# A change to a kernel

A Trainium2 kernel in Tile. Each change is traced through the code before it is run; then its result is given, and at the end why.

## The inputs

From the reference program:

~~~python
D_MODEL = 1024
BATCH = 1
SEQ = 1024
DEPTH = 1
CHUNK = 64
N_MIXERS = 2
EXPAND = 2
D_INNER = EXPAND * D_MODEL
SC_WIDTH = 3
SSD_HEAD_DIM = 64
SSD_HEADS = D_INNER // SSD_HEAD_DIM
SSD_GROUPS = 8
SSD_HPG = SSD_HEADS // SSD_GROUPS
SSD_STATE = 128
SSD_CONV = 4
SSD_XBC = D_INNER + 2 * SSD_GROUPS * SSD_STATE
SSD_IN = D_INNER + SSD_XBC + SSD_HEADS
N_SC_LAYERS = (DEPTH + N_MIXERS - 1) // N_MIXERS
N_SSD_LAYERS = DEPTH // N_MIXERS
EPS = 1e-6
kernel_name = "hybrid_shortconv_ssd_sandwich"
_drawn_inputs = setup_inputs
def setup_inputs(seed: int = 0) -> dict:
    key = jax.random.key(seed)
    ks = jax.random.split(key, 16)
    f32 = jnp.float32
    x = jax.random.normal(ks[0], (BATCH, SEQ, D_MODEL), f32)
    pre_norm = 1.0 + 0.02 * jax.random.normal(ks[1], (DEPTH, D_MODEL), f32)
    post_norm = 1.0 + 0.02 * jax.random.normal(ks[2], (DEPTH, D_MODEL), f32)
    sc_w_in = jax.random.normal(ks[3], (N_SC_LAYERS, D_MODEL, 4 * D_INNER), f32) * D_MODEL ** -0.5
    sc_conv_w = jax.random.normal(ks[4], (N_SC_LAYERS, SC_WIDTH, D_INNER), f32) * SC_WIDTH ** -0.5
    sc_w_out = jax.random.normal(ks[5], (N_SC_LAYERS, D_INNER, D_MODEL), f32) * D_INNER ** -0.5
    ssd_w_in = jax.random.normal(ks[6], (N_SSD_LAYERS, D_MODEL, SSD_IN), f32) * D_MODEL ** -0.5
    ssd_conv_w = jax.random.normal(ks[7], (N_SSD_LAYERS, SSD_CONV, SSD_XBC), f32) * SSD_CONV ** -0.5
    ssd_conv_b = 0.01 * jax.random.normal(ks[8], (N_SSD_LAYERS, SSD_XBC), f32)
    dt0 = jnp.exp(jax.random.uniform(ks[9], (N_SSD_LAYERS, SSD_HEADS), f32,
                                     math.log(1e-3), math.log(1e-1)))
    ssd_dt_bias = dt0 + jnp.log(-jnp.expm1(-dt0))
    ssd_a_log = jnp.log(jax.random.uniform(ks[10], (N_SSD_LAYERS, SSD_HEADS), f32, 1.0, 16.0))
    ssd_d_skip = 1.0 + 0.1 * jax.random.normal(ks[11], (N_SSD_LAYERS, SSD_HEADS), f32)
    ssd_norm = 1.0 + 0.02 * jax.random.normal(ks[12], (N_SSD_LAYERS, D_INNER), f32)
    ssd_w_out = jax.random.normal(ks[13], (N_SSD_LAYERS, D_INNER, D_MODEL), f32) * D_INNER ** -0.5
    return {"x": x, "pre_norm": pre_norm, "post_norm": post_norm,
            "sc_w_in": sc_w_in, "sc_conv_w": sc_conv_w, "sc_w_out": sc_w_out,
            "ssd_w_in": ssd_w_in, "ssd_conv_w": ssd_conv_w, "ssd_conv_b": ssd_conv_b,
            "ssd_dt_bias": ssd_dt_bias, "ssd_a_log": ssd_a_log, "ssd_d_skip": ssd_d_skip,
            "ssd_norm": ssd_norm, "ssd_w_out": ssd_w_out}
def setup_inputs(seed=0):
    import zlib
    import numpy as np
    out = dict(_drawn_inputs(seed))
    spreads = {}
    factors = {}
    for name, (base, spread) in spreads.items():
        noise = np.random.default_rng([zlib.crc32(name.encode()), seed]).standard_normal(out[name].shape)
        drawn = base * np.exp(spread * noise) if base else spread * noise
        out[name] = __import__('jax').numpy.asarray(drawn.astype(out[name].dtype))
    for name, factor in factors.items():
        out[name] = (out[name] * factor).astype(out[name].dtype)
    return out
~~~

## The kernel

This version passes the check below. Parts that the changes do not touch are left out, as marked.

~~~python
import heapq
from contextlib import ExitStack
import numpy as np
import concourse.bass as bass
import concourse.tile as tile
from concourse import mybir
from concourse.masks import make_identity
from concourse._compat import with_exitstack
F32 = mybir.dt.float32
F32R = mybir.dt.float32r
BF16 = mybir.dt.bfloat16
AF = mybir.ActivationFunctionType
ALU = mybir.AluOpType
EPS = 1e-6
WARM = 14
PAGES = 32
# ... lines 17 to 22 stand in the diff
    5, 6, 31, 29, 30, 28, 23, 0, 10, 11, 27, 26, 7, 4, 29, 31, 15, 16, 13, 3, 21, 22, 1, 20, 26, 27, 25, 30, 4, 7,
)
PLAN = {
# ... lines 26 to 42 left out
    "boost": {
# ... lines 44 to 77 left out
        5448: 1.19, 5450: -0.03, 5505: -0.12, 5571: 1.09, 5572: -1.26, 5601: 0.19, 5611: 0.27, 5679: -0.21,
        5749: -0.7, 5760: -1.44, 5769: 0.06, 5848: 0.14, 5925: -0.34, 5937: -1.08, 5990: -0.34, 6034: -0.07,
        6035: 2.55, 6087: 1.04, 6179: -0.46, 6188: -0.35, 6189: 1.07, 6228: -0.69, 6330: 0.39, 6433: -0.09,
# ... lines 81 to 87 stand in the diff
        self.tile, self.steps, self.ids, self.dtype = tile, steps, ids, dtype
    @property
    def shape(self):
        return (self.tile.parts, *self.ids.shape[1:])
    def _with(self, step, ids, dtype=None):
        return View(self.tile, self.steps + (step,), ids, dtype or self.dtype)
    def __getitem__(self, at):
        at = at if isinstance(at, tuple) else (at,)
        return self._with(("__getitem__", (at,), {}), self.ids[(slice(None), *at[1:])])
    def bitcast(self, dtype):
        ids = self.ids
        if dtype == BF16:
            ids = np.repeat(ids, 2, axis=-1)
        return self._with(("bitcast", (dtype,), {}), ids, dtype)
# ... lines 102 to 105 left out
    def rearrange(self, pattern, **sizes):
# ... lines 107 to 128 left out
        ids = self.ids.reshape([size[s] for s in flat_left])
        ids = ids.transpose([flat_left.index(s) for g in groups(right) for s in g])
        ids = ids.reshape([int(np.prod([size[s] for s in g])) for g in groups(right)])
        return self._with(("rearrange", (pattern,), sizes), ids)
    def real(self):
        out = self.tile.get()
        for name, args, kw in self.steps:
            if name == "__getitem__":
                at = args[0]
# ... lines 138 to 141 left out
class Tile(View):
    __slots__ = ("pool", "args", "kw", "made", "parts", "writes", "reads", "left", "space", "key", "read", "summed", "n", "slot")
    def __init__(self, pool, shape, dtype, kw):
        ids = np.arange(int(np.prod(shape[1:]))).reshape(1, *shape[1:])
        super().__init__(self, (), ids, dtype)
        self.pool, self.args, self.kw, self.made, self.parts = pool, (shape, dtype), kw, None, shape[0]
        self.writes, self.reads, self.left, self.read, self.summed = [], [], 0, False, False
        self.space, self.key = pool.space, (pool, kw["tag"])
        pool.plan.made += 1
        self.n = pool.plan.made
        self.slot = None
    def get(self):
        if self.made is None:
            kw = self.kw
            if kw["tag"] == "pg":
                kw = dict(kw, tag=f"pg{self.slot}", bufs=1)
            self.made = self.pool.pool.tile(list(self.args[0]), self.args[1], **kw)
        return self.made
class Pool:
    def __init__(self, plan, pool, bufs, space):
        self.plan, self.pool, self.bufs, self.space, self.gate, self.users = plan, pool, bufs, space, None, []
    def tile(self, shape, dtype, **kw):
        t = Tile(self, list(shape), dtype, kw)
        self.plan.room.setdefault(t.key, kw.get("bufs", self.bufs))
        if not self.plan.recording:
            if kw["tag"] == "pg":
                t.slot = self.plan.slots.pop(0)
            t.get()
            self.plan.taken.setdefault(t.key, []).append(t)
        return t
class Op:
    __slots__ = ("lock", "order", "base", "move", "others", "lead", "est", "engine", "name", "args", "kw", "n", "needs", "feeds", "dur", "lat", "waits", "late", "tiles", "news", "start", "ideal", "pos", "soft")
U_LAYOUT = (
    ((0, 3, 4), 320),
# ... lines 176 to 188 stand in the diff
            if n == 0:
# ... lines 190 to 196 stand in the diff
        self.low, self.pool = low, pool
    def tile(self, shape, dtype, tag, **kw):
        pool = self.low if int(tag[2:]) in LOW_PAGES else self.pool
        return pool.tile(shape, dtype, tag=tag, **kw)
class Engine:
    def __init__(self, plan, engine, name):
        self.plan, self.engine, self.name = plan, engine, name
    def __getattr__(self, name):
        return lambda *args, **kw: self.plan.call(self.engine, self.name, name, args, kw)
class Plan:
    ISSUE = {"sync": 0.3, "gpsimd": 1.2, "scalar": 0.1}
    def __init__(self, nc):
        self.nc, self.recording, self.ops, self.room, self.taken, self.made = nc, False, [], {}, {}, 0
        self.slots = list(HEAD_SLOTS)
        for name in ("tensor", "vector", "scalar", "gpsimd", "sync"):
            setattr(self, name, Engine(self, getattr(nc, name), name))
    def pool(self, pool, bufs, space="sbuf"):
        return Pool(self, pool, bufs, space)
    def swap(self, close, gone, make, bufs):
        new = Pool(self, None, bufs, "sbuf")
        op = Op()
        op.engine, op.name, op.n, op.needs, op.feeds, op.news, op.tiles = "none", None, len(self.ops), set(gone.users), [], [], set()
# ... lines 219 to 225 left out
        op.args, op.kw = turn, None
        self.ops.append(op)
        new.gate = op.n
        return new
    @staticmethod
    def plain(a):
        return a.real() if isinstance(a, View) else a
    def call(self, engine, where, name, args, kw):
        if not self.recording:
            getattr(engine, name)(*(self.plain(a) for a in args), **{k: self.plain(a) for k, a in kw.items()})
            return
        op = Op()
        op.engine, op.name, op.args, op.kw, op.n = where, (engine, name), args, kw, len(self.ops)
        outs = [a for a in args[:1] if isinstance(a, View)] + [kw[k] for k in ("accum_out",) if k in kw]
        ins = [a for a in args[1:] if isinstance(a, View)]
        ins += [a for k, a in kw.items() if isinstance(a, View) and k != "accum_out"]
        op.needs, op.feeds, op.news, op.lock, op.move = set(), [], [], False, 0.0
        op.tiles = {v.tile for v in outs + ins}
        for v in ins:
            lo, hi = int(v.ids.min()), int(v.ids.max())
            op.needs.update(o for a, b, o in v.tile.writes if a <= hi and b >= lo)
            v.tile.reads.append((lo, hi, op.n))
            v.tile.read = True
        for v in outs:
            lo, hi = int(v.ids.min()), int(v.ids.max())
            t = v.tile
            if t.made is None and not t.writes:
                op.news.append(t)
            t.summed |= where == "tensor"
            for past in (t.writes, t.reads):
                op.needs.update(o for a, b, o in past if a <= hi and b >= lo)
                past[:] = [x for x in past if not (lo <= x[0] and x[1] <= hi)]
# ... lines 258 to 264 left out
        psum = any(v.tile.space == "psum" for v in outs + ins)
# ... lines 266 to 290 left out
        self.recording, self.clock = True, 0.0
# ... lines 292 to 295 left out
        ops = self.ops
# ... lines 297 to 314 left out
        ops = self.ops
# ... lines 316 to 334 left out
                if op.tiles and not op.news and all(t.space == "dram" for t in op.tiles):
# ... lines 336 to 362 left out
    def arrange(self, p):
        ops = self.ops
# ... lines 365 to 370 left out
        slots = self.slots = [n for n in range(PAGES) if n not in held]
        todo = {e: [] for e in ("none", "tensor", "vector", "scalar", "gpsimd", "sync")}
        for op in ops:
            op.waits = len(op.needs)
# ... lines 375 to 407 left out
        def pick(e):
# ... lines 409 to 413 left out
            for k in range(len(q) - 1, -1, -1):
# ... lines 415 to 427 left out
                if first is None:
                    first = op
                    held = own[0] == "gpsimd" or "gpsimd" in wait
# ... lines 431 to 435 left out
        def take():
# ... lines 437 to 439 left out
            if op.late - p["take"] > t - self.shift or own[0] == "gpsimd" or "gpsimd" in wait:
# ... lines 441 to 446 left out
        own, wait = [None, None], {}
# ... lines 448 to 455 left out
        def pass_on(e):
            own[1] = None
            if own[0] is None and other[e] in wait:
                grant(other[e], wait.pop(other[e]), True)
        def turn(what):
# ... lines 461 to 477 left out
            elif other[e] in wait:
                grant(other[e], wait.pop(other[e]), True)
# ... lines 480 to 487 left out
        while left:
# ... lines 489 to 529 left out
            if not events:
                stuck = [(e, q[-1].name and q[-1].name[1], q[-1].waits, [x.kw["name"] for x in q[-1].news], q[-1].late) for e, q in todo.items() if q]
                live = sorted({x.kw["name"] for op in order for x in op.tiles if x.left and x.key[1] == "pg"})
                nxt = min((op.late - op.lead + self.shift for e, q in todo.items() if e not in ("tensor", "none") for op in q if op.waits == 0 and room(op)), default=None)
# ... lines 534 to 546 left out
            while events and events[0][0] <= t + 1e-9:
# ... lines 548 to 553 left out
                for o in op.feeds:
                    ops[o].waits -= 1
# ... lines 556 to 579 left out
        self.recording = False
# ... lines 581 to 585 left out
        self.ops = []
# ... lines 587 to 597 left out
):
    nc = plan = Plan(tc.nc)
    P = 128
    _, L, D = x.shape
    CI = w_out.shape[1]
    NT = L // P
    NK = D // P
    NC = CI // P
    HB = 512
    NE = D // HB
    TAPS = conv_w.shape[1]
    KH = NK // 2
    TH = NT // 2
# ... lines 611 to 617 left out
    small = plan.pool(ctx.enter_context(tc.tile_pool(name="small", bufs=2)), 2)
# ... lines 619 to 621 left out
    psum = plan.pool(ctx.enter_context(tc.tile_pool(name="psum", bufs=8, space=bass.MemoryType.PSUM)), 8, "psum")
    dram = plan.pool(ctx.enter_context(tc.tile_pool(name="dram", bufs=1, space=bass.MemoryType.DRAM)), 1, "dram")
    ctx.enter_context(tc.manual_schedule())
    def bank(name):
        return psum.tile([P, HB], F32, tag="bank", name=name)
    def page(name, dtype=F32, shape=(HB,)):
        return pages.tile([P, *shape], dtype, tag="pg", name=name, bufs=PAGES)
    def flat(t):
        return t.rearrange("p a b -> p (a b)")
# ... lines 631 to 636 left out
    TK = {"d": 0, "e": 1, "g": 2, "c": 3}
    y_d = dram.tile([P, NC, L], F32, tag="y_d", name="y_d")
    s_d = dram.tile([P, 4, CH, HB], F32, tag="s_d", name="s_d")
    t_d = dram.tile([P, 4, CH, HB], F32, tag="t_d", name="t_d")
    CQ = CH // 2
    tb_d = dram.tile([P, 2, 2, CQ, HB], F32, tag="tb_d", name="tb_d")
# ... lines 643 to 648 stand in the diff
        if also is None:
            nc.vector.tensor_scalar(ve, ss, more, None, op0=ALU.add)
        elif more is not EPS:
            nc.vector.tensor_scalar(ve, ss, more, also, op0=ALU.add, op1=ALU.add)
# ... lines 653 to 667 left out
    raws, sums, wt = {}, {}, {}
# ... lines 669 to 679 left out
    def block(p, n, k):
        return flat(raws[p, n, k])
    def add_s(p, kinds):
        if p >= len(PAIRS):
            return
        for i in kinds:
            if i == "d":
                t = block(p, 1, 0)
                nc.gpsimd.tensor_sub(t, block(p, 0, 0), t)
            else:
                t = page(f"s{i}_{p}")
                if i == "e":
                    nc.gpsimd.tensor_add(t, block(p, 1, 0), block(p, 1, 1))
                elif i == "c":
                    nc.gpsimd.tensor_sub(t, sums[p, "e"], block(p, 0, 0))
                else:
                    nc.gpsimd.tensor_sub(t, block(p, 0, 1), sums[p, "c"])
            sums[p, i] = t
    def split(src, hi, lo):
        nc.scalar.copy(hi, src)
        nc.vector.tensor_sub(lo, src, hi.bitcast(F32))
    def source(p, i):
        return block(p, *BLOCK[i]) if i in BLOCK else sums[p, i]
# ... lines 703 to 716 stand in the diff
        nc.scalar.copy(b, src)
# ... lines 718 to 727 stand in the diff
            split_high(p, i)
            split_low(p, i)
    ORDER = "abcedfg"
    UH, UL = {}, {}
    def new_u(i):
        u = up.tile([P, 2, KH, HB], F32R, tag="u", name=f"u_{i}")
        UH[i], UL[i] = u[:, 0], u[:, 1]
    for i in ORDER[:-1]:
        new_u(i)
    banks = {}
    FIRST = {(0, "d"): (32, 8), (1, "a"): (32, 8)}
    def walk(a, first=None):
        h, n = first or (a.shape[-1] // 16, 4)
        return a.rearrange("p (h c n) -> p c h n", h=h, n=n)
    def first_walk(p, i, k):
        if k or p // 2 < 2:
            return None
        return FIRST.get((p % 2, i))
    def product(p, i, ks=None):
        w = wt[p, i]
        which = {"b": "y", "e": "v", "f": "v"}.get(i, "x")
        first = i in "abe"
        if first and (p, which) not in banks:
            banks[p, which] = bank(f"p{which}_{p}")
        ps = banks[p, which]
        for k in range(KH) if ks is None else ks:
            hi, lo = (h[:, k * P : (k + 1) * P] for h in w)
            last = k == KH - 1
            one = first_walk(p, i, k)
            nc.tensor.matmul(walk(ps, one), lo, walk(UH[i][:, k], one), start=first and k == 0, stop=False, skip_group_check=True)
            nc.tensor.matmul(walk(ps), hi, walk(UL[i][:, k]), start=False, stop=False, skip_group_check=True)
            nc.tensor.matmul(walk(ps), hi, walk(UH[i][:, k]), start=False, stop=last, skip_group_check=True)
    sn, cvs = {}, {}
    def snap(p, i):
        t = page(f"sn{i}_{p}")
        nc.scalar.copy(t, banks[p, "v" if i == "e" else "x"])
        sn[p, i] = t
# ... lines 765 to 767 left out
    def after(p, i):
        c = p // 2
        x_, v_ = banks[p, "x"], banks.get((p, "v"))
        if i in "ace":
            snap(p, i)
        if i == "b":
            t = sn[p, "a"]
            nc.vector.tensor_add(t, banks[p, "y"], t)
        elif i == "d":
            t = sn[p, "e"]
            nc.vector.tensor_add(t, x_, t)
            if p % 2 and DEEP <= c < DEEP_F:
                for j in range(1, TAPS):
                    conv_tap(c, j)
            elif p == len(PAIRS) - 1 or p % 2 and by_seven("f", c) and not by_seven("g", c):
                conv_tap(c, TAPS - 1)
            if p % 2 and not late_conv(c):
                nc.gpsimd.tensor_mul(t, t, cvs[c][:, HB:])
        elif i == "f":
            t = sn[p, "c"]
            nc.vector.tensor_add(t, v_, t)
            if p % 2 and DEEP <= c < DEEP_F:
                return
            if p % 2:
                nc.scalar.activation(t, t, AF.Silu)
                nc.gpsimd.tensor_mul(cvs[c][:, HB:], t, sn[p, "e"])
            else:
                nc.gpsimd.tensor_mul(gpad[:, TAPS - 1 + HB :], t, sn[p, "e"])
        elif i == "g":
            if p % 2:
                last_muls(c)
            elif c < DEEP:
                start_conv(c)
    def last_muls(c):
        cv, x_ = cvs[c][:, :HB], banks[2 * c + 1, "x"]
        nc.vector.tensor_mul(cv, x_, cv)
        nc.vector.tensor_mul(cv, cv, sn[2 * c + 1, "a"])
        if not late_conv(c):
            y_done(c, cvs.pop(c))
    def late_conv(c):
        return by_seven("g", c) and c < NC - 1
    def gate(c):
        nc.vector.tensor_mul(gpad[:, TAPS - 1 : TAPS - 1 + HB], banks[2 * c, "x"], sn[2 * c, "a"])
    def start_conv(c, beside=lambda: None):
# ... lines 812 to 817 left out
    def fetch_s(c):
        if c >= CH:
            ts = [page(f"s{e}_{c}") for e in (0, 1)]
            for e in (0, 1):
                nc.sync.dma_start(ts[e], y_d[:, c - CH, e * HB : (e + 1) * HB])
            far_y[c] = ts
# ... lines 824 to 862 left out
    def sums_plan(at):
        for (n, h), p in at.items():
            js = slice(h * CQ, (h + 1) * CQ)
            far = slice(CH + h * CQ, CH + (h + 1) * CQ)
            to = {i: t_d[:, TK[i], js] for i in "degc"}
            part = lambda rows, e: wov[:, rows, e * HB : (e + 1) * HB]
            src, more = {"e": (part(js, 0), part(js, 1)), "d": (part(js, 1), part(far, 1)),
                         "c": (to["e"], part(far, 1)), "g": (to["c"], part(far, 0))}[n]
            for b in range(CQ):
                SUM_AT.setdefault(max(p - 1, 2), []).append((to[n][:, b : b + 1], src[:, b : b + 1], False))
            for k in (0, 1):
                ks = slice(k * CQ // 2, (k + 1) * CQ // 2)
                SUM_AT.setdefault(p + k, []).append((to[n][:, ks], more[:, ks], True))
    def out_sums(p):
        for to, src, more in SUM_AT.get(p, ()):
# ... lines 878 to 889 left out
    hp = plan.pool(head.enter_context(tc.tile_pool(name="head", bufs=1, reuse_waits="tile")), 1)
    xa = hp.tile([P, TH, D], F32, tag="xa", name="xa")
    bt = flat(xa).rearrange("p (q k l) -> p q k l", q=2, k=KH)
    xb = up.tile([P, TH, D], F32, tag="u", name="xb")
# ... lines 894 to 905 left out
    behind = small.tile([P, 1], F32, tag="behind", name="behind", bufs=1)
# ... lines 907 to 910 left out
        for _ in range(n):
# ... lines 912 to 916 left out
        out, src = flat(UL["e"][:, :2])[:, c0:], xs[t][:, c0:]
        to = sq[:, t : t + 1] if to is None else to
# ... lines 919 to 924 left out
        src = xs[t][:, k * P : (k + 1) * P]
# ... lines 926 to 928 left out
    def by_tile(a):
        return a.rearrange("p (t l) -> p t l", t=TH)
# ... lines 931 to 943 left out
    def plain(p, n, half, part, kks=range(4), first=None, last=None):
# ... lines 945 to 947 left out
        ps, w = banks[p, n, half], plain_w[p, n, part]
        first = part == 0 if first is None else first
        last = part == 1 if last is None else last
        for j, kk in enumerate(kks):
# ... lines 952 to 959 left out
        sn[p, n] = t
# ... lines 961 to 965 left out
    deep = {}
# ... lines 967 to 989 left out
        part = xs[t] if t < TH - 1 else xs[t][:, : KH * P]
# ... lines 991 to 1005 left out
        i, kk = "ab"[k // KH], k % KH
# ... lines 1007 to 1061 left out
    def second(kk):
        t1, t2 = col(kk), col(kk + KH)
# ... lines 1064 to 1066 left out
        deep["f", kk] = page(f"deepf{kk}")
        nc.scalar.activation(deep["f", kk], p22, AF.Copy, scale=g2)
        nc.vector.scalar_tensor_tensor(t1, by_tile(p12), g1, by_tile(bt[:, 0, kk]), op0=ALU.mult, op1=ALU.subtract)
# ... lines 1070 to 1075 stand in the diff
            plain(0, n, 1, part, [kk], first=part == 1 and kk == 0, last=part == 0 and kk == KH - 1)
    product(1, "b", (0, 1))
    turn2(0)
# ... lines 1079 to 1096 left out
    for kk in (2, 3):
        for part in (1, 0):
# ... lines 1099 to 1104 left out
    def t_split(i, src):
        for j in range(2):
            hi, lo = (halves(u[i], j) for u in (UH, UL))
# ... lines 1108 to 1138 left out
    tmp = plan.pool(mixed.enter_context(tc.tile_pool(name="tmp", bufs=1, reuse_waits="tile")), 1)
    gpad = tmp.tile([P, TAPS - 1 + L], F32, tag="gpad", name="gpad")
    fetch(3)
    def first_tap(c):
        cvs[c] = tmp.tile([P, L], F32, tag="cv", name=f"cv_{c}")
        nc.scalar.activation(cvs[c], gpad[:, :L], AF.Copy, scale=tap(c, 0))
    def conv(c, beside=lambda: None):
# ... lines 1146 to 1174 left out
    HH, KQ = HB // 2, KH // 2
    deep_w = {}
    def deep_subs(z, ks):
        for k in ks:
            if z == "f":
                nc.sync.dma_start(uf_d[:, k], deep[z, k][:, HH:])
            (b11, b12), (b21, b22) = ((t[:, :HH], t[:, HH:]) for t in (deep[z, k], deep[z, k + KQ]))
            nc.gpsimd.tensor_sub(b12, b12, b11)
            nc.gpsimd.tensor_sub(b22, b22, b12)
            nc.gpsimd.tensor_sub(b11, b22, b11)
            nc.gpsimd.tensor_sub(b21, b21, b22)
    DEEP_U = {"c'": (KQ, HH), "d'": (0, 0), "g'": (KQ, 0), "e'": (0, HH)}
    def deep_split(z, i, by_bank=False):
# ... lines 1188 to 1194 stand in the diff
            b = beside().rearrange("p (k l) -> p k l", k=KQ)
            for k in range(KQ):
# ... lines 1197 to 1209 stand in the diff
        deep[z, c, part] = t
        if part == 0:
            nc.gpsimd.tensor_add(t[:, :HH], a21, a22)
            nc.gpsimd.tensor_sub(t[:, HH:], t[:, :HH], a11)
        else:
            nc.gpsimd.tensor_sub(t[:, :HH], a11, a21)
            nc.gpsimd.tensor_sub(t[:, HH:], a12, deep[z, c, 0][:, HH:])
    DEEP_W = {"a'": (0, 0), "b'": (0, HH), "e'": (1, 0), "c'": (1, HH), "d'": (2, 0), "f'": (2, HH), "g'": (3, 0)}
    def deep_prep(z, c, i):
# ... lines 1219 to 1221 left out
        if n == 3:
            w = page(f"dw{z}{n}_{c}", F32R, (2, HH))
            hi, lo = w[:, 0], w[:, 1]
            src = rows_of(z, c)[1][1]
        else:
            hi, lo = (page(f"dw{z}{n}{h}_{c}", F32R) for h in "hl")
# ... lines 1228 to 1230 left out
    DEEP_C = {"a'": ("x'", 0, 0), "b'": ("y'", 0, 0), "c'": ("x'", 0, 1), "f'": ("v'", 0, 1),
              "e'": ("v'", 1, 1), "d'": ("x'", 1, 1), "g'": ("x'", 1, 0)}
    def deep_product(z, c, i):
# ... lines 1234 to 1239 stand in the diff
            which, first = z + DEEP_C[i][0], i in ("a'", "b'", "e'")
            if first:
                banks[c, which] = bank(f"p{which[1]}2{z}_{c}")
            ps = banks[c, which]
# ... lines 1244 to 1250 stand in the diff
                uh, ul = (u[z][:, kk, l0 : l0 + HH] for u in (UH, UL))
            nc.tensor.matmul(walk(ps), lo, walk(uh), start=first and k == 0, stop=False, skip_group_check=True)
            nc.tensor.matmul(walk(ps), hi, walk(ul), start=False, stop=False, skip_group_check=True)
            nc.tensor.matmul(walk(ps), hi, walk(uh), start=False, stop=k == KQ - 1, skip_group_check=True)
    def deep_after(c, i):
# ... lines 1256 to 1258 left out
        if i == "d'":
# ... lines 1260 to 1263 left out
            elif by_seven("f", c):
# ... lines 1265 to 1267 left out
                first_tap(c)
            elif c < DEEP_F:
                gate(c)
# ... lines 1271 to 1276 stand in the diff
        g = gpad[:, TAPS - 1 + HB :]
        if i in ("b'", "g'"):
            t, v_ = (t0, banks[p, "v"]) if i == "b'" else (t1, banks[p + 1, "v"])
# ... lines 1280 to 1283 left out
        ps = banks[c, "f" + DEEP_C[i][0]][:, :HH]
# ... lines 1285 to 1295 left out
    def deep_after_g(c, i):
# ... lines 1297 to 1300 left out
        ps = banks[c, "g" + DEEP_C[i][0]][:, :HH]
# ... lines 1302 to 1314 left out
        else:
            x_ = banks[2 * c, "x"]
            nc.vector.tensor_add(t[:, HH:], ps, t[:, HH:])
# ... lines 1318 to 1323 stand in the diff
    UNITS = [(side, i, h) for i, h in OUT if i not in "bf" for side in "uy"]
    fetched, OP = [], {}
# ... lines 1326 to 1350 left out
        src = fetched[2]
# ... lines 1352 to 1405 left out
    def split_small(i, n):
# ... lines 1407 to 1410 left out
        for z, src in enumerate((small_src[i, "S4"], small_src[i, "X"])):
            for j in range(CQ // 2):
                split(flat2(src[j]), t[:, z, 0, 2 * j : 2 * j + 2], t[:, z, 1, 2 * j : 2 * j + 2])
    END = len(PAIRS) - 1
    TODO = {2 * DEEP_F + 3 + 2 * j: j + CH for j in range(CH)}
    sums_plan({(n, h): 15 + 4 * "ecdg".index(n) + 2 * h for n in "ecdg" for h in (0, 1)})
    slots = [("a", 2), ("b", 2)]
    for p in range(2, len(PAIRS)):
        q, c = p + 1, p // 2
        f7, g7 = (by_seven(z, c) for z in "fg")
        if p % 2 == 0:
            sub = {"e": "ba bb", "a": "bc be", "d": "fa fb"}
            if not f7:
                sub |= {"d": "", "f": "gb ga", "a": "bc be gf"}
        elif f7:
            sub = {"c": "fc fe", "e": "bf ff bd fd", "d": "bg fg gb ga", "a": "gf gc ge"}
        else:
# ... lines 1428 to 1433 stand in the diff
                slots += subs("gg gd", c - 1)
            slots += subs(sub.get(i, ""))
# ... lines 1436 to 1442 left out
    def load_ug():
        for k in range(KH):
            deep["g", k] = page(f"deepg{k}")
# ... lines 1446 to 1454 stand in the diff
        ("e", 2 * DEEP): lambda: (deep_split("b", "d'", True), deep_subs("f", [0, 1])),
        ("d", 2 * DEEP): load_ug,
        ("a", 2 * DEEP + 1): lambda: [deep_split("f", i, True) for i in ("c'", "e'", "d'")],
        ("c", 2 * DEEP + 1): lambda: (deep_split("b", "g'", True), deep_split("f", "g'", True)),
        ("e", 2 * DEEP + 1): lambda: deep_subs("g", [0, 1]),
        ("d", 2 * DEEP + 1): lambda: [deep_split("g", i, True) for i in ("c'", "e'", "g'", "d'")],
    }
# ... lines 1462 to 1468 stand in the diff
        while ready[0] < len(slots) and at[ready[0]] < at[n + 1] + LEAD:
            slot = slots[ready[0]]
# ... lines 1471 to 1477 stand in the diff
        if i in "acg":
            split_unit()
# ... lines 1480 to 1498 left out
    for n, slot in enumerate(slots):
        if slot[2:]:
# ... lines 1501 to 1507 left out
            if (z, i) != ("f", "c'"):
                prepare(n)
            if z == "f":
# ... lines 1511 to 1516 stand in the diff
                    at_end("g")
                continue
            deep_after(c, i)
            if (i, c) == ("f'", NC - 1):
                third_unit(0)
            elif i == "g'" and c == NC - 1:
# ... lines 1523 to 1532 stand in the diff
            first_chunk(i)
        if i == "c":
            if p % 2 and p // 2 < DEEP:
                nc.scalar.activation(sn[p, "a"], sn[p, "a"], AF.Silu)
# ... lines 1537 to 1550 stand in the diff
            if p % 2 and by_seven("g", p // 2) and f7 or p == END - 1:
                for part in (0, 1):
                    deep_sums("g", p // 2, part)
# ... lines 1554 to 1559 left out
            if p in TODO:
                add_t(TODO[p])
            out_sums(p)
# ... lines 1563 to 1568 stand in the diff
                if f7 and (q, "c") not in wt:
                    split_w(q, "c")
                if not late_conv(prev):
# ... lines 1572 to 1576 left out
        elif i == "g":
            if p % 2 and q <= END and q // 2 >= DEEP:
                deep_sums("b", q // 2, 0)
        elif i == "a":
            if p % 2 and prev > 0 and late_conv(prev):
                y_done(prev, done[prev])
                add_y(prev)
            if p % 2 == 0 and prev >= DEEP:
                for t in (sn[p - 1, "c"], sn[p - 1, "a"]):
                    nc.scalar.activation(t, t, AF.Silu)
                to = sn[p - 1, "e"] if late_conv(prev) else cvs[prev][:, HB:]
                nc.gpsimd.tensor_mul(to, sn[p - 1, "c"], sn[p - 1, "e"])
        if DEEP < NC and (i, p) in UNDER:
            UNDER[i, p]()
        if p == END - 1 and i in "cd":
            fetch_unit()
        if p == END:
            at_end(i)
    add_y(NC - 1)
    p2 = plan.swap(mixed.close, tmp, lambda: ctx.enter_context(tc.tile_pool(name="p2", bufs=1, reuse_waits="tile")), 1)
# ... lines 1597 to 1604 left out
    C11, C12 = ([acc[:, j, q] for q in range(TH)] for j in range(2))
    C22 = []
    xr = {}
    ob = {}
    def out_mm(i, h, q):
# ... lines 1610 to 1612 left out
        ps, u, y = ob[which, q], OP["u", i, h], OP["y", i, h]
        for k in range(CQ):
            hi, lo = (y[:, z, k, q * P : (q + 1) * P] for z in (0, 1))
            first, last = i in "abe" and h == 0 and k == 0, h == 1 and k == CQ - 1
# ... lines 1617 to 1651 left out
    def finish(t):
# ... lines 1653 to 1657 left out
        if t < TH:
            z = o[late]
            nc.vector.scalar_tensor_tensor(z, z, rs, gl, op0=ALU.mult, op1=ALU.mult)
            nc.gpsimd.tensor_add(z, z, r[late])
        else:
            z = page(f"gx{t}")
            nc.vector.tensor_mul(z, o[late], gl)
            nc.vector.scalar_tensor_tensor(z, z, rs, r[late], op0=ALU.mult, op1=ALU.add)
            store(t, late, z)
        nc.vector.scalar_tensor_tensor(o[early], o[early], rs, r[early], op0=ALU.mult, op1=ALU.add)
        store(t, early, o[early])
        if t < TH:
            store(t, late, z)
    def combine(i, q):
        x_, v_ = ob["x", q], ob.get(("v", q))
        if i == "a":
            nc.scalar.copy(C11[q], x_)
        elif i == "c":
            nc.scalar.copy(C12[q], x_)
        elif i == "d":
            nc.vector.tensor_add(C22[q], x_, C22[q])
        elif i == "e":
            C22.append(page(f"c22_{q}"))
            nc.scalar.copy(C22[q], v_)
            nc.vector.tensor_add(C12[q], v_, C12[q])
        else:
            norm_square(q + TH, 0)
    def finish_row(t):
        if t + 2 < NT:
            load_res(t + 2)
        (finish_last if t == NT - 1 else finish)(t)
    def small_mm(of_, i):
        which = {"b'": "y'", "e'": "v'", "f'": "v'"}.get(i, "x'")
        first = i in ("a'", "b'", "e'")
# ... lines 1692 to 1698 left out
        if i in OUT_B:
            n, b0 = OUT_B[i]
            uh, ul = (small_op[of_, n][:, z, :, b0 : b0 + HH] for z in (0, 1))
        else:
            uh, ul = (small_op[of_, "X"][:, 1, z] for z in (0, 1))
        for j in (0, 1):
            ps = ob[which][:, j * HH : (j + 1) * HH]
            for k in range(CQ):
                hi, lo = (y[:, k, j * P : (j + 1) * P] for y in (yh, yl))
# ... lines 1708 to 1795 left out
def kernel(**inputs):
# ... lines 1797 to 1801 left out
    for name in _INS:
        a = np.ascontiguousarray(inputs[name])
        arrays[f"in_{name}"] = a
        args.append(
            nc.dram_tensor(f"in_{name}", a.shape, mybir.dt.from_np(a.dtype), kind="ExternalInput").ap()
        )
    shape = arrays["in_x"].shape
    args.append(nc.dram_tensor("out_0", shape, F32, kind="ExternalOutput").ap())
# ... lines 1810 to 1813 left out
~~~

## The check

Each version is built for the chip and then run in the instruction-level simulator with its race detector on. The run must end, and the outputs must be finite and agree with the reference within bounds. A version can fail by a data race, a semaphore race, a deadlock, NaN or inf, wrong values, a read of memory that it has not written, or a refusal by the build. The simulator fills memory that was never written with NaN and refuses most reads of bytes that still belong to an earlier tile. Tile gives a tile its slot at its first write; tiles of one tag take their slots in the order in which the code first writes them, while other ready work may be reordered; a deadlock over slots is found when the kernel is built.

## Change 1, to the kernel above

~~~diff
--- before.py
+++ after.py
@@ -17,6 +17,8 @@
 DEEP = 2
 DEEP_F = 2
 DEEP_G = 2
+DEEP_E = 4
+LAST_E = 14
 LEAD = 7.0
 HEAD_SLOTS = (
     0, 23, 31, 30, 29, 28, 27, 26, 25, 24, 22, 21, 20, 1, 19, 18, 2, 17, 16, 15, 14, 3, 13, 12, 11, 10, 4, 7, 9, 8,
@@ -81,7 +83,7 @@
         6485: -0.79, 6552: 1.57,
     },
 }
-BY_BANK_DEEP = (("b", 0), ("b", 1), ("b", 2), ("f", 0), ("f", 2))
+BY_BANK_DEEP = tuple((z, n) for z in "befg" for n in range(4))
 class View:
     __slots__ = ("tile", "steps", "ids", "dtype")
     def __init__(self, tile, steps, ids, dtype):
@@ -176,13 +178,19 @@
     ((1, 2, 5, 6), 192),
 )
 LOW_PAGES = (3, 10, 11, 13, 15, 16, 5, 6, 8, 9)
-U_SLOTS = (5, 4, 2, 6, 1, 3, 0, 0, 5, 2, 6, 4, 1, 3, 0, 5, 2, 6, 4, 1, 6, 3, 0, 4, 2, 5, 6, 1, 0, 3, 2, 4, 5, 6, 0, 4, 1, 5, 3, 6, 0, 2)
+U_SLOTS = {
+    "u_a": 5, "u_b": 4, "u_c": 2, "u_e": 6, "u_d": 1, "u_f": 3, "xb": 0, "u_g": 0, "ou_a0": 5, "oy_a0": 2,
+    "ou_a1": 6, "oy_a1": 4, "oB1_b": 1, "oB3_b": 3, "oA1_b": 0, "oA2_b": 5, "oB2_b": 2, "oA3_b": 6, "ox_b": 4,
+    "oy_c0": 1, "ou_c0": 6, "oy_c1": 3, "ou_c1": 0, "oy_e0": 4, "ou_e0": 2, "oy_e1": 5, "ou_e1": 6, "oA1_f": 1,
+    "oB1_f": 0, "oB2_f": 3, "oA2_f": 2, "oA3_f": 4, "oB3_f": 5, "ox_f": 6, "ou_d0": 0, "oy_d0": 4, "oy_d1": 1,
+    "ou_d1": 5, "oy_g0": 3, "ou_g0": 6, "oy_g1": 0, "ou_g1": 2,
+}
 def gap(ctx, tc, name, size):
     if size:
         ctx.enter_context(tc.tile_pool(name=name, bufs=1)).tile([128, size // 4], F32, tag=name, name=name)
 class Shelves:
     def __init__(self, ctx, tc):
-        self.at, self.slots = {}, list(U_SLOTS)
+        self.at = {}
         for n, (slots, room) in enumerate(U_LAYOUT):
             pool = ctx.enter_context(tc.tile_pool(name=f"up{n}", bufs=1))
             self.at.update({s: pool for s in slots})
@@ -190,7 +198,7 @@
                 self.low = ctx.enter_context(tc.tile_pool(name="low_pages", bufs=1))
             gap(ctx, tc, f"room{n}", room)
     def tile(self, shape, dtype, tag, **kw):
-        s = self.slots.pop(0)
+        s = U_SLOTS[kw["name"]]
         return self.at[s].tile(shape, dtype, tag=f"u{s}", **dict(kw, bufs=1))
 class Pages:
     def __init__(self, low, pool):
@@ -643,6 +651,8 @@
     tx_d = dram.tile([P, 2, CQ, HB // 2], F32, tag="tx_d", name="tx_d")
     ug_d = dram.tile([P, KH, HB], F32, tag="ug_d", name="ug_d")
     uf_d = dram.tile([P, CQ // 2, HB // 2], F32, tag="uf_d", name="uf_d")
+    ue_d = dram.tile([P, KH, HB], F32, tag="ue_d", name="ue_d")
+    us_d = dram.tile([P, 3, 2, HB], F32R, tag="us_d", name="us_d")
     def rstd(ss, name, more=EPS, also=None):
         n = ss.shape[-1]
         ve, rs = (small.tile([P, n], F32, tag=f"{tag}{n}", name=f"{tag}_{name}") for tag in ("ve", "rs"))
@@ -703,14 +713,13 @@
     def split_high(p, i):
         wt[p, i] = [page(f"w{i}{h}_{p}", F32R) for h in "hl"]
         nc.scalar.copy(wt[p, i][0], source(p, i))
-    LAST = {"b": NC, "f": NC - 1, "g": NC - 2}
+    LAST = {"b": NC, "f": NC - 1, "g": NC - 1, "e": LAST_E}
     def by_seven(z, c):
-        return {"b": DEEP, "f": DEEP_F, "g": DEEP_G}[z] <= c < LAST[z]
+        return {"b": DEEP, "f": DEEP_F, "g": DEEP_G, "e": DEEP_E}[z] <= c < LAST[z]
     beside_bank = []
     def beside():
-        if not beside_bank:
-            beside_bank.append(bank("beside"))
-        return beside_bank[0]
+        beside_bank.append(bank(f"beside{len(beside_bank)}"))
+        return beside_bank[-1]
     def split_by_bank(src, hi, lo):
         b = beside()[:, : src.shape[-1]]
         nc.scalar.copy(hi, src)
@@ -718,10 +727,14 @@
         nc.vector.tensor_sub(lo, b, hi.bitcast(F32))
     def split_low(p, i):
         hi, lo = wt[p, i]
-        nc.vector.tensor_sub(lo, source(p, i), hi.bitcast(F32))
+        src = source(p, i)
+        if by_seven("f", p // 2):
+            src = beside()
+            nc.scalar.copy(src, source(p, i))
+        nc.vector.tensor_sub(lo, src, hi.bitcast(F32))
     def split_w(p, kinds):
         for i in kinds if p < len(PAIRS) else "":
-            if i in "adg" and by_seven("f", p // 2):
+            if by_seven("f", p // 2):
                 wt[p, i] = [page(f"w{i}{h}_{p}", F32R) for h in "hl"]
                 split_by_bank(source(p, i), *wt[p, i])
                 continue
@@ -1070,6 +1083,7 @@
         nc.vector.scalar_tensor_tensor(t2, by_tile(p22), g2, t1, op0=ALU.mult, op1=ALU.subtract)
         nc.scalar.copy(by_tile(UH["e"][:, kk]), t1)
         low("f", kk, p22, kk + KH)
+        nc.sync.dma_start(by_tile(ue_d[:, kk]), t1)
         nc.vector.tensor_sub(by_tile(UL["e"][:, kk]), t1, by_tile(UH["e"][:, kk]).bitcast(F32))
     def plain_late(kk, part):
         for n in (0, 1):
@@ -1188,7 +1202,9 @@
         k0, l0 = DEEP_U[i]
         ls = slice(l0, l0 + HH)
         own = i != "e'"
-        if own:
+        if own and z == "e":
+            deep[z, i] = [page(f"us{i[0]}{h}", F32R, (KQ, HH)) for h in "hl"]
+        elif own:
             deep[z, i] = [tmp.tile([P, KQ, HH], F32R, tag="ub", name=f"u{z}{i[0]}{h}_deep", bufs=18) for h in "hl"]
         his, los = deep[z, i] if own else (UH[z][:, :KQ, ls], UL[z][:, :KQ, ls])
         if by_bank:
@@ -1197,13 +1213,26 @@
                 nc.scalar.copy(his[:, k], deep[z, k0 + k][:, ls])
                 nc.scalar.copy(b[:, k], deep[z, k0 + k][:, ls])
             nc.vector.tensor_sub(los, b, his.bitcast(F32))
+            if own and z == "e":
+                for n, t in enumerate(deep.pop((z, i))):
+                    nc.sync.dma_start(us_d[:, "cdg".index(i[0]), n], flat(t))
             return
         for k in range(KQ):
             split(deep[z, k0 + k][:, ls], his[:, k], los[:, k])
     def rows_of(z, c):
         return [(t[:, :HH], t[:, HH:]) for t in (row_of(z, p) for p in (2 * c, 2 * c + 1))]
+    def fetch_us(c):
+        for n, i in enumerate("cdg"):
+            deep["e", i + "'", c] = [page(f"us{i}{h}_{c}", F32R, (KQ, HH)) for h in "hl"]
+            for k, t in enumerate(deep["e", i + "'", c]):
+                nc.sync.dma_start(flat(t), us_d[:, n, k])
+    def ahead_e(c):
+        add_s(2 * c + 1, "ecdf")
+        for part in (0, 1):
+            deep_sums("e", c, part)
+        fetch_us(c)
     def row_of(z, p):
-        return sums[p, "f"] if z == "f" else block(p, z == "g", 1)
+        return sums[p, z] if z in "ef" else block(p, z == "g", 1)
     def deep_sums(z, c, part):
         (a11, a12), (a21, a22) = rows_of(z, c)
         t = page(f"ds{z}{part}_{c}")
@@ -1234,6 +1263,12 @@
         n, off = DEEP_W[i]
         if z == "f" and i in ("b'", "g'"):
             ps, first = banks[2 * c + (i == "g'"), "v"], False
+        elif z == "e" and i in ("b'", "f'", "g'"):
+            b = (2 * c + (i == "g'"), "v")
+            first = b not in banks
+            if first:
+                banks[b] = bank(f"pv_{b[0]}")
+            ps = banks[b][:, HH if i == "f'" else 0 :]
         elif z == "g" and i in ("b'", "f'", "g'"):
             ps, first = banks[2 * c + (i == "g'"), "x"][:, HH if i == "f'" else 0 :], False
         else:
@@ -1244,7 +1279,9 @@
         ps = ps[:, :HH]
         for k in range(KQ):
             hi, lo = (h[:, off + k * P : off + (k + 1) * P] for h in deep_w[z, c, n])
-            if (z, i) in deep:
+            if (z, i, c) in deep:
+                uh, ul = (t[:, k] for t in deep[z, i, c])
+            elif (z, i) in deep:
                 uh, ul = (t[:, k] for t in deep[z, i])
             else:
                 kk, l0 = {"a'": (k, 0), "b'": (k + KQ, 0), "e'": (k, HH), "f'": (k + KQ, HH)}[i]
@@ -1271,6 +1308,31 @@
                 first_tap(c)
             else:
                 start_conv(c)
+    def deep_after_e(c, i):
+        if i in ("b'", "f'"):
+            return
+        if i == "g'":
+            v_ = banks[2 * c + 1, "v"]
+            ps, t = banks[c, "ex'"][:, :HH], page(f"es1_{c}")
+            nc.scalar.copy(t[:, :HH], ps)
+            nc.vector.tensor_add(v_[:, HH:], banks[c, "ev'"][:, :HH], t[:, :HH])
+            nc.vector.tensor_add(v_[:, :HH], v_[:, :HH], t[:, :HH])
+            snap(2 * c + 1, "e")
+            after(2 * c, "d")
+            return
+        if i == "d'":
+            return
+        ps = banks[c, "e" + DEEP_C[i][0]][:, :HH]
+        if i == "a'":
+            deep["e", c, "s"] = page(f"es0_{c}")
+        t = deep["e", c, "s"]
+        if i != "e'":
+            nc.scalar.copy(t[:, HH:] if i == "c'" else t[:, :HH], ps)
+        else:
+            v_ = banks[2 * c, "v"]
+            nc.vector.tensor_add(t[:, HH:], ps, t[:, HH:])
+            nc.vector.tensor_add(v_, v_, t)
+            snap(2 * c, "e")
     def deep_after_f(c, i):
         p = 2 * c
         t0, t1 = sn[p, "c"], sn.get((p + 1, "c"))
@@ -1318,6 +1380,8 @@
             nc.vector.tensor_add(x_, x_, t)
             if late_conv(c):
                 gate(c)
+                if by_seven("e", c) and by_seven("e", c + 1):
+                    first_tap(c)
                 for part in (0, 1):
                     deep_sums("b", c + 1, part)
     OUT = [(i, h) for i in "abcefdg" for h in (0, 1)]
@@ -1428,6 +1492,35 @@
             sub = {"c": "gc ge", "e": "bf bd", "f": "bg gg gd"}
         def subs(todo, c=c):
             return [(z, s + "'", c) for z, s in todo.split() if by_seven(z, c)]
+        def more(todo, c=c):
+            slots.extend((z, s + "'", c) for z, s in todo.split() if by_seven(z, c))
+        e7, e7_last, e7_next = (by_seven("e", n) for n in (c, c - 1, c + 1))
+        if e7 and p % 2 == 0:
+            slots.append(("c", p))
+            if e7_last:
+                more("gf gc ge", c - 1)
+                more("ea eb")
+                slots.append(("d", p))
+                more("gg gd", c - 1)
+                more("ef ec")
+            else:
+                more("gg gd", c - 1)
+                more("ea eb")
+                slots.append(("d", p))
+                more("ef ec")
+            slots += [("e", p), ("a", q)]
+            more("ee ed eg ba bb")
+            continue
+        if e7:
+            slots += [("c", p), ("e", p)]
+            more("bc be fa fb")
+            slots.append(("d", p))
+            more("bf bd fc fe")
+            slots.append(("a", q))
+            more("bg ff fd fg ga gb")
+            if not e7_next:
+                more("gf gc ge")
+            continue
         for i in "ced" if f7 else "cedf":
             slots.append((i, p))
             if i == "c" and p % 2 == 0:
@@ -1446,9 +1539,16 @@
             nc.sync.dma_start(deep["g", k], ug_d[:, k])
     def restore_u(z):
         t = page(f"u{z}", shape=(KQ, HH))
-        nc.sync.dma_start(t, ug_d[:, :KQ, HH:] if z == "g" else uf_d)
+        nc.sync.dma_start(t, uf_d if z == "f" else (ug_d if z == "g" else ue_d)[:, :KQ, HH:])
         split(t, *(u[z][:, :KQ, HH:] for u in (UH, UL)))
+    def load_ue():
+        for k in range(KH):
+            deep["e", k] = page(f"deepe{k}")
+            nc.sync.dma_start(deep["e", k], ue_d[:, k])
     UNDER = {
+        ("d", 2 * DEEP_E - 2): load_ue,
+        ("c", 2 * DEEP_E - 1): lambda: deep_subs("e", [0, 1]),
+        ("e", 2 * DEEP_E - 1): lambda: [deep_split("e", i, True) for i in ("c'", "e'", "d'", "g'")],
         ("e", 2 * DEEP - 1): lambda: deep_subs("b", [0]),
         ("f", 2 * DEEP - 1): lambda: deep_subs("b", [1]),
         ("c", 2 * DEEP): lambda: (deep_split("b", "c'", True), deep_split("b", "e'", True)),
@@ -1462,7 +1562,7 @@
     at, t = [], 0.0
     for slot in slots:
         at.append(t)
-        t += 0.72 if slot[2:] else 2.72
+        t += 0.69 if slot[2:] else 0.0 if slot[0] == "e" and by_seven("e", slot[1] // 2) else 2.65
     at.append(t)
     ready = [2]
     def prepare(n):
@@ -1471,7 +1571,7 @@
             if slot[2:]:
                 z, i, c = slot
                 deep_prep(z, c, i)
-            elif slot[::-1] not in wt:
+            elif slot[::-1] not in wt and not (slot[0] == "e" and by_seven("e", slot[1] // 2)):
                 split_w(*slot[::-1])
             ready[0] += 1
     def at_end(i):
@@ -1511,6 +1611,9 @@
                 if not early:
                     deep_after_f(c, i)
                 continue
+            if z == "e":
+                deep_after_e(c, i)
+                continue
             if z == "g":
                 deep_after_g(c, i)
                 if (i, c) == ("d'", NC - 1):
@@ -1523,10 +1626,14 @@
                 nc.scalar.activation(sn[2 * c + 1, "a"], sn[2 * c + 1, "a"], AF.Silu)
             continue
         i, p = slot
-        f7 = by_seven("f", p // 2)
-        product(p, i)
+        f7, e7 = (by_seven(z, p // 2) for z in "fe")
+        hook = i == "e" and e7
+        if not hook:
+            product(p, i)
         ahead = DEEP <= (p - (i == "a")) // 2 < DEEP_F and (i, p % 2) in (("d", 1), ("a", 0))
         for step in (after, prepare) if ahead else (prepare, after):
+            if step is after and (hook or i == "d" and e7 and p % 2 == 0):
+                continue
             step(*((n,) if step is prepare else (p, i)))
         q, prev = p + 1, p // 2 - 1
         if p == 2:
@@ -1537,14 +1644,15 @@
             if q in TODO:
                 fetch_t(TODO[q])
             if p % 2 == 0 and p > 2:
-                if late_conv(prev):
+                if not late_conv(prev):
+                    fetch_s(prev)
+                elif not (e7 and by_seven("e", prev)):
                     first_tap(prev)
-                else:
-                    fetch_s(prev)
             if p % 2 == 0 and p // 2 >= DEEP and not late_conv(prev):
                 deep_sums("b", p // 2, 1)
         elif i == "e":
-            add_s(q, "ecdf" if f7 else "ec")
+            if not (e7 and p % 2 == 0):
+                add_s(q, "ecdf" if f7 else "ec")
             if f7 and p % 2 == 0:
                 for part in (0, 1):
                     deep_sums("f", p // 2, part)
@@ -1563,6 +1671,8 @@
         elif i == "d":
             if p + 2 <= END:
                 fetch(p + 2)
+            if p % 2 and by_seven("e", p // 2 + 1):
+                ahead_e(p // 2 + 1)
             if not f7:
                 add_s(q, "d")
             if p % 2 == 0 and p > 2:
~~~

### Trace

1. The hunks, in order.
   - Constants: `DEEP_E = 4`, `LAST_E = 14`. `BY_BANK_DEEP` becomes all 16 pairs of "befg" and 0..3.
   - `U_SLOTS` becomes a dict read by `kw["name"]`.
   - New DRAM tiles: `ue_d` [P, KH, HB] F32 and `us_d` [P, 3, 2, HB] F32R.
   - `LAST`/`by_seven` gain "e", and g's end moves to NC-1. `beside()` takes a fresh bank on every call. `split_low` and `split_w` go through PSUM when f is by seven.
   - `second`: a DMA of `t1` to `ue_d[:, kk]`.
   - `deep_split`: for "e", the c', d' and g' halves go to `us…` pages and then by DMA to `us_d`. New `fetch_us` and `ahead_e`; `row_of` accepts "e".
   - `deep_product`: an "e" branch into the `pv_` banks, and operands keyed by `(z, i, c)`.
   - `deep_after_e` is new. Late conv gets an earlier `first_tap`.
   - Slot list, `UNDER`, `restore_u`, slot times, `prepare` and the main loop learn about "e".

2. Shelf dict. The old list began 5, 4, 2, 6, 1, 3, 0, 0, 5, 2, 6, 4. The dict gives u_a 5, u_b 4, u_c 2, u_e 6, u_d 1, u_f 3, xb 0, u_g 0, ou_a0 5, oy_a0 2, ou_a1 6, oy_a1 4. Its rows hold 10+9+9+9+5 = 42 names, the old length. `name=f"u_{i}"` and `name="xb"` match; the other makers are left out.

3. Saving e's operand. `nc.sync.dma_start(by_tile(ue_d[:, kk]), t1)` stores [P, 4, 128] F32. `t1` has just been written by `scalar_tensor_tensor` and is the source of `UH["e"][:, kk]`. Both sides are F32, as far as `xa` and `xb` show. Tile tracks the DMA's read of `t1`, so a later overwrite waits. This is a plain copy, legal on SP.

4. Does `deep_split("e", "e'", True)` destroy data that is still needed? `own` is false, so it overwrites `UH["e"][:, :KQ, HH:]`. It runs under `("e", 2 * DEEP_E - 1)`, which is slot ("e", 7), after `product(7, "e")` was recorded. Chunk 4 (p = 8) is the first by seven. a', b' and f' read the three other corners, which stay untouched. Chunks 14 and 15 need the full operand again; `restore_u` has an `ue_d` path for it, but its call site is left out. That point is neither closed nor a finding.

5. Accumulation for e at c = 4. b' creates `banks[8, "v"]` with `first` true. `start=first and k == 0` clears the bits of the whole 2 KiB bank, as the Trainium skill's PSUM page states. f' then targets `banks[b][:, HH:]` without start: its first matmul finds clear bits and overwrites, and its second adds. g' creates `banks[9, "v"]` and writes its first half.
   The algebra: a' is kept in `t[:, :HH]` and a'+c' in `t[:, HH:]`. At e', `ev'` is added to the latter, then `tensor_add(v_, v_, t)` gives a'+b' and f'+a'+c'+e'. The slots run "ef ec" before "ee", so f' is present. At g', `ps` holds a'+c'+d'. `v_[:, HH:]` takes `ev'` plus that, and `v_[:, :HH]` takes g' plus that. All four quarters are right.

6. Do f's b' and g' then accumulate on bits that are clear? They write `ps[:, :HH]` of the same banks, whose bits e's b' and g' set. VectorE's write leaves those bits alone, so the matmul adds to the new values. The second half of bank 9 has clear bits, but f puts no matmul there. Each vector add has a single PSUM tensor input. This closes.

7. Order of the sums. At ("d", 7), `fetch(9)` precedes `ahead_e(4)`, which runs `add_s(9, "ecdf")` and reads `sums[8, "e"]`. The latter came from `add_s(q, …)` at ("e", 7), since p = 7 is not e7. For c = 5, p = 9 is odd, so `not (e7 and p % 2 == 0)` still runs `add_s(10, …)` before slot ("d", 9). `fetch_us(4)` comes after the `us_d` writes under ("e", 7).
   Could `prepare` ask for "ea" too early? After ("d", 7) come four deep slots (2.76), an "a" (2.65) and three more (2.07), 7.48 before ("c", 8). That is past `LEAD = 7.0`, so `deep["e", 4, 0]` exists first.

8. The DMAs of step 1 around `us_d`, by dtype. The page tiles are
   `deep[z, i] = [page(f"us{i[0]}{h}", F32R, (KQ, HH)) for h in "hl"]`
   and the destination is
   `us_d = dram.tile([P, 3, 2, HB], F32R, …)`.
   The write is `nc.sync.dma_start(us_d[:, "cdg".index(i[0]), n], flat(t))`, and the read back is `nc.sync.dma_start(flat(t), us_d[:, n, k])` into F32R pages again.
   Shapes agree: `flat(t)` is [P, 2·256] = [P, 512], and `us_d[:, j, n]` is [P, 512].
   Is a DMA between two F32R tensors a plain copy? The Trainium skill's page "DMA: Bandwidth & Descriptors" says a float32r source is taken as float32, so any float32r destination counts as a cast. It says casts are SWDGE only and that this is enforced at build time. These DMAs are issued from `nc.sync`, which is HWDGE.

9. Does a view change the dtype on the way? `flat` is a `rearrange`, and `rearrange` returns `self._with(("rearrange", …), ids)` with the dtype unchanged. `us_d[...]` goes through `__getitem__`, also unchanged. Neither line calls `.bitcast(F32)`, which the code does use elsewhere, as in `hi.bitcast(F32)`. `Plan.call` in its emitting form passes `self.plain(a)` straight to the engine's `dma_start`. So the real call has an F32R destination on SP.

10. Are these lines reached? `("e", 2 * DEEP_E - 1): lambda: [deep_split("e", i, True) for i in ("c'", "e'", "d'", "g'")]` is keyed ("e", 7). That slot exists, because p = 7 is not e7 and the loop appends e. The guard `DEEP < NC` is 2 < 16. c' is own with z = "e", so the first two stores follow. `fetch_us` adds six loads for each chunk from 4 to 13. None of this depends on a schedule.

11. The other printed DRAM spills, for comparison: `y_d`, `s_d`, `t_d`, `tb_d`, `ug_d`, `uf_d` and `ue_d`. Their declarations shown are F32, and `restore_u` loads an F32 page and only then splits it into F32R. The F32R-to-F32R transfer is therefore new here, and no printed line of the passing version shows it being accepted.

12. Slots. `beside()` now takes one of the 8 "bank" slots per use and gives it back after its last read, instead of pinning one. The "us" pages add six live pages per chunk out of `PAGES = 32`. `arrange` has a `stuck` branch for when no event remains, and `PLAN` is only partly printed. Whether the page traffic fits cannot be computed from the printed lines, so a slot deadlock stays possible but unsupported.

13. Weighing. The arithmetic, PSUM bits, key names and order of sums hold where printed. The certain fault is step 8: a float32r destination on the SP queue, which is a casting DMA that only GpSimd may issue. It is met when the recorded ops are emitted, on every schedule. Behind it rank a planner deadlock over pages and a missing restore of `UH["e"]` for chunks 14 and 15, both resting on left-out lines. The forecast is that the build refuses the kernel at the `us_d` DMA.

Verdict before the run: the build refuses it (chance of passing: 17 in 100).

### Result

The version was refused by the build.

~~~text
ValueError: only gpsimd can initiate dmas that cast (dtypes that differ, or float32r to float32r), but attempted to cast in_=AP(tensor=Tile(name='usch_1828', shape=VecI64([128, 2, 256]), dtype=dt.float32r, base_partition=0, manual_sbuf_range=None, manual_base_name=None, donated_from=None), offset=0, ap=[[512, 128], [1, 512]], const_val=None, runtime_checks=(), dep_tracking_offset=None) to out=AP(tensor=Tile(name='us_d_100', shape=VecI64([128, 3, 2, 512]), dtype=dt.float32r, base_partition=0, manual_sbuf_range=None, manual_base_name=None, donated_from=None), offset=0, ap=[[3072, 128], [1, 512]], const_val=None, runtime_checks=(), dep_tracking_offset=None)
  line 1902, in kernel_body: plan.flush(PLAN)
  line 370, in flush: self.emit(order)
  line 593, in emit: self.call(op.name[0], op.engine, op.name[1], op.args, op.kw)
  line 243, in call: getattr(engine, name)(*(self.plain(a) for a in args), **{k: self.plain(a) for k, a in kw.items()})
~~~

## Trying a fix

Step 8 found this fault. The message's `in_` is the page `usch_1828`, float32r, and its `out` is `us_d_100`, also float32r: the `deep_split` store on `nc.sync`. The loads in `fetch_us` make the same slip. Float32 storage frees the store; the load that rounds belongs on gpsimd.

~~~diff
--- before.py
+++ after.py
@@ -653,5 +653,5 @@
     uf_d = dram.tile([P, CQ // 2, HB // 2], F32, tag="uf_d", name="uf_d")
     ue_d = dram.tile([P, KH, HB], F32, tag="ue_d", name="ue_d")
-    us_d = dram.tile([P, 3, 2, HB], F32R, tag="us_d", name="us_d")
+    us_d = dram.tile([P, 3, 2, HB], F32, tag="us_d", name="us_d")
     def rstd(ss, name, more=EPS, also=None):
         n = ss.shape[-1]
@@ -1216,5 +1216,5 @@
             if own and z == "e":
                 for n, t in enumerate(deep.pop((z, i))):
-                    nc.sync.dma_start(us_d[:, "cdg".index(i[0]), n], flat(t))
+                    nc.sync.dma_start(us_d[:, "cdg".index(i[0]), n], flat(t).bitcast(F32))
             return
         for k in range(KQ):
@@ -1226,5 +1226,5 @@
             deep["e", i + "'", c] = [page(f"us{i}{h}_{c}", F32R, (KQ, HH)) for h in "hl"]
             for k, t in enumerate(deep["e", i + "'", c]):
-                nc.sync.dma_start(flat(t), us_d[:, n, k])
+                nc.gpsimd.dma_start(flat(t), us_d[:, n, k])
     def ahead_e(c):
         add_s(2 * c + 1, "ecdf")
~~~

The store now moves F32 to F32, a plain copy for sync. The load goes from F32 to F32R on gpsimd, which may cast, and its values were rounded before the store. The new risk is the plan: six loads for each of ten chunks move to the gpsimd queue, and the order that `arrange` finds may change or get stuck over the 32 pages. Faults behind left-out lines may also show, so passing is likely but not sure. Chance of passing: 62 in 100.

The patched version gave wrong values.

~~~text
output 0 (1, 1024, 1024): relative error 5.551e-01 (under 2e-2 is asked for); farthest at (0, 950, 635): -1.3649613857269287 for 4.305524826049805
~~~

### A second try, on top of the first

The first fault is gone: the version builds and runs, and an error that the refusal hid now shows. The new slot list for odd `p` of an e7 chunk puts `("a", q)` before "bg ff fd fg ga gb". With q = 2c + 2, the slot's `elif i == "a"` branch takes `Silu` in place of `sn[2c + 1, "c"]` and `sn[2c + 1, "a"]`, then multiplies by `sn[2c + 1, "e"]`. The passing list had "bg fg gb ga" before that slot. Now `deep_after_f` meets "fg", whose `t1` is that same `sn[p + 1, "c"]`, only after its Silu; "bg" likely completes the "a" page likewise. Chunks 4 to 13 are hit. The repair restores that order in the slot list, since the branch also serves chunks ordered correctly.

~~~diff
--- before.py
+++ after.py
@@ -1517,6 +1517,7 @@
             slots.append(("d", p))
             more("bf bd fc fe")
+            more("bg ff fd fg")
             slots.append(("a", q))
-            more("bg ff fd fg ga gb")
+            more("ga gb")
             if not e7_next:
                 more("gf gc ge")
~~~

Both pages now hold their full sums before the Silu, as in the passing version. The same slots remain, so the time total up to the next chunk is unchanged, and "ga gb" need nothing that slot a makes. The recorded order shifts, so the plan over 32 pages and 8 banks may change. The call that restores `UH["e"]` for chunks 14 and 15 is not printed; if it is missing, values stay wrong. Passing is somewhat more likely than not. Chance of passing: 66 in 100.

The patched version passed the check.

The pass confirms that slot order was the remaining fault: the two runs differ only in it. It does not show that "bg" completes the "a" page, a guess at left-out lines, nor how a chip would behave, as the patched version was not run on one. The line of `deep_after_f` that adds into `t1` for "fg" is left out as well, and so is the line that places `("a", q)` in the passing list; the twin in `after` for `i == "f"` shows such an addition. "bg", "ff", "fd" and "fg" moved together, so the run does not tell which of them had to move. The two patches together cure both faults; they give up the early slot `("a", q)` and move the `us_d` loads off the sync queue.

## Why change 1 failed

The deciding rule for the refusal stands in the message and in the Trainium skill's DMA page: a float32r source is read as float32, so a float32r destination always casts, and only GpSimd may issue a casting DMA. Before the change the printed code split an F32 page into F32R on the engines, as `restore_u` does, and the printed spills were F32. The first patch declares `us_d` as F32 and views the stored page as F32, a plain copy for sync, and lets gpsimd issue the load that casts.

The second rule is one of order in the code: an in-place `Silu` must be recorded after the last addition that it is meant to cover. Dependencies follow the recorded order, so they make the late addition wait for the `Silu` and cannot put it first. No race is raised; the sum is simply taken after the nonlinearity. The old slot list protected these lines by closing "bg fg" before `("a", q)`.

On a chip. The build refuses this version, so no program exists and nothing reaches a chip.

The trace in hindsight. Step 8 decided the refusal, with step 9 ruling out a dtype change on the way and step 10 showing that the lines are reached. Step 11's list of printed DRAM tiles leaves out `tx_d`, which is F32 as well.

Step 13 went too far in saying that the arithmetic and the order of sums hold where printed. Step 7 checked when the operand sums are made, not when the product sums are complete, and so passed over the `Silu` at slot `("a", q)`; the wrong values of the first try showed it.

Recounted: 10+9+9+9+5 = 42 dict names against 42 old list entries; 2.76 + 2.65 + 2.07 = 7.48, above `LEAD = 7.0`; six loads for each chunk from 4 to 13.

The planner deadlock of step 12 did not occur: the refusal came in `emit(order)`, after an order had been found, and the patched version was built and ran. The restore of step 4 is borne out by the right values of the patched version, which leaves the lines of `restore_u` as they were. Step 5 took for granted that b' is issued before f' in one bank; their column ranges are disjoint and the planner's ordering lines are left out, so the pass bears on the patched version's schedule only.

To carry over. When a change adds a DMA between a float32r tile and one of the kernel's own DRAM tiles, for values already rounded, check the dtype of the destination as well as whether the two ends match: a float32r destination counts as a cast, so on the sync or scalar queue view both ends as float32, or issue the DMA from GpSimd. When a change reorders a list of work, check for every step that needs a finished sum, such as an in-place `Silu`, that all the additions it is meant to cover still come before it.
